# A change to a kernel

A Trainium2 kernel in raw Bass. Each change is traced through the code before it is run; then its result is given, and at the end why.

## The inputs

From the reference program:

~~~python
D_MODEL = 2048
BATCH = 1
SEQ = 256
DEPTH = 1
EPS = 1e-6
HALF_STEP = 0.5
MIX_WIDTH = D_MODEL
A_WIDTH = MIX_WIDTH // 2
A_HEAD_DIM = 128
A_HEADS = A_WIDTH // A_HEAD_DIM
A_CHUNK = 128
B_WIDTH = MIX_WIDTH - A_WIDTH
B_HEAD_DIM = 64
B_HEADS = B_WIDTH // B_HEAD_DIM
B_GROUPS = 2
B_STATE = 128
B_CONV = 4
B_CHUNK = 256
B_CONV_DIM = B_WIDTH + 2 * B_GROUPS * B_STATE
DT_MIN = 0.001
DT_MAX = 0.1
IN_PROJ_DIM = 2 * A_WIDTH + B_WIDTH + B_CONV_DIM + B_HEADS
D_FF = 5504
kernel_name = 'hybrid_gmlp_ssd_macaron_block'
~~~

The reference program's inputs, by name, type and shape:

~~~text
x: float32 [1, 256, 2048]
ffn1_norm_pre: float32 [1, 2048]
ffn1_norm_post: float32 [1, 2048]
ffn1_w_gate: float32 [1, 2048, 5504]
ffn1_w_up: float32 [1, 2048, 5504]
ffn1_w_down: float32 [1, 5504, 2048]
mix_norm_pre: float32 [1, 2048]
mix_norm_post: float32 [1, 2048]
w_in: float32 [1, 2048, 4624]
sgu_norm: float32 [1, 1024]
w_spatial: float32 [1, 8, 128, 128]
b_spatial: float32 [1, 8, 128]
conv_w: float32 [1, 4, 1536]
conv_b: float32 [1, 1536]
dt_bias: float32 [1, 16]
a_log: float32 [1, 16]
d_skip: float32 [1, 16]
ssm_norm: float32 [1, 1024]
w_out: float32 [1, 2048, 2048]
ffn2_norm_pre: float32 [1, 2048]
ffn2_norm_post: float32 [1, 2048]
ffn2_w_gate: float32 [1, 2048, 5504]
ffn2_w_up: float32 [1, 2048, 5504]
ffn2_w_down: float32 [1, 5504, 2048]
~~~

## The kernel

This version passes the check below. Parts that the changes do not touch are left out, as marked.

~~~python
import concourse.bass as bass
from concourse import mybir
from contextlib import ExitStack
F32 = mybir.dt.float32
F32R = mybir.dt.float32r
ACT = mybir.ActivationFunctionType
ALU = mybir.AluOpType
P = 128
EPS = 1e-6
RAW_SLOTS = 4
CHUNK = 16
def hybrid_block(nc, x_in, f1_pre, f1_post, f1_gate, f1_up, f1_down, mix_pre, mix_post, w_in,
                 sgu_norm, w_spatial, b_spatial, conv_w, conv_b, dt_bias, a_log, d_skip, ssm_norm,
                 w_out, f2_pre, f2_post, f2_gate, f2_up, f2_down, out):
    T, D = x_in.shape[1], x_in.shape[2]
    TT = T // P
    KD = D // P
    KF = f1_gate.shape[2] // P
    A_HEADS = w_spatial.shape[1]
    A_WIDTH = A_HEADS * P
    SSM_HEADS = dt_bias.shape[1]
    PAIRS = SSM_HEADS // 2
    B_WIDTH = PAIRS * P
    CONV_TILES = conv_b.shape[1] // P
    TAPS = conv_w.shape[1]
    PAD = TAPS - 1
    GROUPS = (CONV_TILES - PAIRS) // 2
    GROUP_PAIRS = PAIRS // GROUPS
    COL_U, COL_V, COL_Z = 0, A_WIDTH, 2 * A_WIDTH
    COL_CONV = COL_Z + B_WIDTH
    DT_ROW = P - SSM_HEADS
    COL_DT_WINDOW = w_in.shape[2] - P
# ... lines 33 to 35 left out
    W_TILES = 1 + CONV_TILES + A_HEADS + PAIRS + A_HEADS
# ... lines 37 to 47 left out
    PROJ = [("dt", 0, COL_DT_WINDOW)]
    PROJ += [("conv", c, COL_CONV + c * P) for c in range(CONV_TILES)]
    PROJ += [("v", h, COL_V + h * P) for h in range(A_HEADS)]
    PROJ += [("z", q, COL_Z + q * P) for q in range(PAIRS)]
    PROJ += [("u", h, COL_U + h * P) for h in range(A_HEADS)]
# ... lines 53 to 80 stand in the diff
    PARAM_ROWS = [("f1_pre", f1_pre), ("f1_post", f1_post), ("mix_pre", mix_pre), ("mix_post", mix_post),
                  ("f2_pre", f2_pre), ("f2_post", f2_post), ("sgu", sgu_norm), ("ssm", ssm_norm),
# ... lines 83 to 87 left out
    FIRST_ROWS = col
    column["conv_w"] = col
    PARAMS = col + TAPS * CONV_TILES
    assert FIRST_ROWS <= P and TAPS * CONV_TILES <= P
    ctx = ExitStack()
    with ctx:
        at = [(nc.sbuf_base + 31) // 32 * 32]
        def place(name, shape, dtype=F32, offset=None):
            size = 4
            for s in shape[1:]:
                size *= s
            if offset is None:
                offset = at[0]
                at[0] += (size + 31) // 32 * 32
            return nc.alloc_sbuf_tensor_at(name, shape, dtype, offset=offset)
# ... lines 103 to 106 left out
        xg = place("xg", [P, KD, 2 * T], F32R)
# ... lines 108 to 113 left out
        ident = place("ident", [P, P])
        root_table_scratch = place("root_table_scratch", [P, 1])
        ones = place("ones", [P, P])
# ... lines 117 to 131 left out
        x_squares = place("x_squares", [P, KD, T])
        w_rows = place("w_rows", [P, A_HEADS, P])
        assert at[0] <= mixed_end
        decay_group = [place("decay_group0", [P, GROUP_PAIRS, 2, T + P], offset=h_at + 8 * TILE),
                       place("decay_group1", [P, GROUP_PAIRS, 2, T + P], offset=h_at)]
        at[0] = mixed_end
        causal = place("causal", [P, P])
        x_rows = place("x_rows", [P, TT, B_WIDTH])
# ... lines 140 to 146 stand in the diff
        c_state = place("c_state", [P, GROUPS, T])
        proj = place("proj", [P, 2, T])
# ... lines 149 to 152 left out
        u_act = place("u_act", [P, 2, T])
        v_sum = place("v_sum", [P, T])
        y_square = place("y_square", [P, T])
# ... lines 156 to 161 stand in the diff
        a_rows = place("a_rows", [P, SSM_HEADS])
        skip = place("skip", [P, PAIRS])
        dt_raw, dt_abs, dt_exp, dt_one, dt_log, dt_den, dt_zero, dt, dt_a, decay_sum = (
            place(name, HT) for name in ("dt_raw", "dt_abs", "dt_exp", "dt_one", "dt_log", "dt_den",
                                         "dt_zero", "dt", "dt_a", "decay_sum"))
        v_var = place("v_var", [P, TT])
        v_scale = place("v_scale", [P, TT])
        assert at[0] <= h_end, (at[0], h_end)
        x_conv = place("x_conv", [P, PAIRS, T], offset=y_at)
        v_rows = place("v_rows", [P, TT, A_WIDTH], offset=y_at + 4 * PAIRS * T)
# ... lines 172 to 174 left out
        params_nat = place("params_nat", [P, 2, P])
# ... lines 176 to 178 left out
        acc = [psum("acc0", [P, 2, 512]), psum("acc1", [P, 2, 512])]
        bank_turn = psum("bank_turn", [P, 512])
        bank_decay = psum("bank_decay", [P, 512])
        bank_mix = psum("bank_mix", [P, 512])
        bank_sum = psum("bank_sum", [P, 512])
        bank_spread = bank_mix
        bank_gate = bank_decay
        end_banks = [bank_turn, bank_decay, bank_mix, bank_sum]
        def sem(name):
            return ctx.enter_context(nc.semaphore(name))
        raw_loaded = [sem(f"raw_loaded{s}") for s in range(RAW_SLOTS)]
        high_ready, low_ready, high_used, low_used = (
            sem(s) for s in ("high_ready", "low_ready", "high_used", "low_used"))
        low_half_ready, acc_read = sem("low_half_ready"), sem("acc_read")
        scaled_ready, silu_ready, product_ready, h_high_ready, h_ready = (
            sem(s) for s in ("scaled_ready", "silu_ready", "product_ready", "h_high_ready", "h_ready"))
        squares_ready, square_sum_ready = sem("squares_ready"), sem("square_sum_ready")
        row_sums, variance_ready, inverse_ready, root_ready, diag_made, scale_spread = (
            sem(s) for s in ("row_sums", "variance_ready", "inverse_ready", "root_ready", "diag_made",
                             "scale_spread"))
# ... lines 199 to 209 stand in the diff
            sem(s) for s in ("x_turned", "out_turned", "out_copied", "out_copied_act", "stored"))
        mixer_loaded, masks_ready, w_masked = sem("mixer_loaded"), sem("masks_ready"), sem("w_masked")
        proj_ready, conv_started, conv_step, conv_act_ready = (
            sem(s) for s in ("proj_ready", "conv_started", "conv_step", "conv_act_ready"))
        turned, turn_read = sem("turned"), sem("turn_read")
        summed, sum_read = sem("summed"), sem("sum_read")
        gate_summed, gate_read, last_u_ready = sem("gate_summed"), sem("gate_read"), sem("last_u_ready")
        dt_step_dve, dt_step_act, dt_ready, da_ready = (
            sem(s) for s in ("dt_step_dve", "dt_step_act", "dt_ready", "da_ready"))
        diag_ready, decay_spread, decay_clamped, decay_exp, decay_ready, x_dt_ready = (
            sem(s) for s in ("diag_ready", "decay_spread", "decay_clamped", "decay_exp", "decay_ready",
# ... lines 221 to 228 left out
        v_step, v_inverse, v_scale_ready, v_rows_ready = (
            sem(s) for s in ("v_step", "v_inverse", "v_scale_ready", "v_rows_ready"))
        u_ready, ya_step, ya_raw_ready, ya_high_ready, ya_ready = (
            sem(s) for s in ("u_ready", "ya_step", "ya_raw_ready", "ya_high_ready", "ya_ready"))
        block = ctx.enter_context(nc.Block())
        def at_least(eng, s, value):
            if not (isinstance(value, int) and value <= 0):
                eng.wait_ge(s, value)
        def f32(ap):
            return ap.bitcast(F32)
        def spread(ap, shape, *axes):
            for a in axes:
# ... lines 241 to 248 stand in the diff
        def phase(name):
            n0, t0 = first[name]
            return n0, n0 % RAW_SLOTS, t0, t0 % 2
        PRE = {"gate1": 0, "proj": 1, "gate2": 2}
# ... lines 253 to 257 left out
        GROUP = 2
        X_GROUPS = KD // GROUP
        def x_tiles(g):
            return slice(GROUP * g, GROUP * (g + 1))
        @block.sync
        def _(sp):
# ... lines 264 to 267 left out
            def rows(w):
# ... lines 269 to 308 left out
        def _(act):
            def split_high(n, s, blocks):
                s %= RAW_SLOTS
                act.wait_ge(raw_loaded[s], n * 4 + (16 - 4 * s))
                at_least(act, high_used, n - 1)
                at_least(act, low_ready, n - 1)
                act.activation(high[:, s % 2, 0:blocks, :], raw[:, s, 0:blocks, :],
                               ACT.Copy).then_inc(high_ready, 1)
# ... lines 317 to 333 left out
            def result_tile(n_end, t, parity, d, r, gain, split, norm=None):
# ... lines 335 to 341 left out
                act.wait_ge(acc_read, t + 1)
# ... lines 343 to 346 left out
                act.activation(y[:, bass.ds(d, 1), :], total[:].unsqueeze(1), ACT.Copy,
                               scale=gain(d)).then_inc(y_ready, 1)
                if norm is not None and split is not None:
                    split_high(*split)
# ... lines 351 to 363 stand in the diff
                n0, s0, t0, p0 = phase(gate_phase)
                p = PRE[gate_phase]
# ... lines 366 to 375 left out
            def down(which, down_phase, post_name):
                n0, s0, t0, p0 = phase(down_phase)
# ... lines 378 to 389 left out
                with act.Fori(0, KD // 2 - 1) as i:
                    for u in range(2):
                        tile(i * 8 + (n0 + 4 * u), s0, i * 2 + (t0 + u), p0 + u, i * 2 + u,
                             i * 2 + (r0 + u), gain_at, DOWN[0:2])
                for d in (KD - 2, KD - 1):
# ... lines 395 to 410 stand in the diff
            act.dma_start(w_rows[:], w_spatial[0].rearrange("h t s -> t h s")).then_inc(mixer_loaded, 16)
            act.dma_start(b_rows[:].rearrange("p h t -> p (h t)"),
                          b_spatial.rearrange("l h t -> l (h t)").to_broadcast([P, A_HEADS * P])
# ... lines 414 to 420 left out
            def activate(i):
                kind, k, _ = PROJ[i]
# ... lines 423 to 447 left out
            def conv_silu(c):
                act.wait_ge(conv_step, PAD * (c + 1))
                to = (x_conv[:, c, :] if c < PAIRS else b_state[:, c - PAIRS, :]
                      if c < PAIRS + GROUPS else c_state[:, c - PAIRS - GROUPS, :])
                act.activation(to, conv[:], ACT.Silu).then_inc(conv_act_ready, 1)
            def mixer_job(kind, k):
                if kind == "dt_rows":
                    act.wait_ge(turn_read, TURNS.index((kind, k)) + 1)
                    act.activation(dt_abs[:], dt_raw[:], ACT.Abs).then_inc(dt_step_act, 1)
                    act.wait_ge(dt_step_act, 1)
# ... lines 458 to 484 stand in the diff
                                   x_conv[:, qs, :], ACT.Copy).then_inc(yb_high_ready, 1)
                elif kind == "gating":
                    act.wait_ge(ya_raw_ready, k + 1)
                    act.activation(mixed[:, k, 0:T], gated[:], ACT.Copy).then_inc(ya_high_ready, 1)
# ... lines 489 to 503 left out
            n0, s0, t0, p0 = phase("wout")
# ... lines 505 to 521 left out
        def _(dve):
            def split_low(n, s, blocks):
                s %= RAW_SLOTS
                dve.wait_ge(high_ready, n + 1)
                at_least(dve, low_used, n - 1)
                dve.tensor_tensor(low[:, s % 2, 0:blocks, :], raw[:, s, 0:blocks, :],
                                  f32(high[:, s % 2, 0:blocks, :]), ALU.subtract).then_inc(low_ready, 1)
# ... lines 529 to 553 left out
            def scale_diagonal(m):
# ... lines 555 to 560 left out
                for t in range(TT):
                    last = dve.tensor_scalar(scale_diag[:, t, :], ident[:], token_scale[:, t:t + 1], None,
# ... lines 563 to 568 left out
            def scale_y(b, g):
                ys = y[:, x_tiles(g), :]
                dve.tensor_tensor(ys, ys, spread(bank_spread[:, 0:T], [P, GROUP, T], 1),
                                  ALU.mult).then_inc(y_scaled, 1)
# ... lines 573 to 576 left out
            def x_low(p, g):
                for k in range(GROUP * g, GROUP * (g + 1)):
                    dve.wait_ge(xg_high_ready, KD * p + k + 1)
                    dve.scalar_tensor_tensor(xg[:, k, T:2 * T], x[:, k, :], param(GAIN[p], k),
                                             f32(xg[:, k, 0:T]), ALU.mult,
# ... lines 582 to 592 stand in the diff
                                      x_squares[:, 4 * c:4 * c + 4, :], ALU.add
                                      ).then_inc(x_square_sum_ready, 1)
# ... lines 595 to 606 left out
            def ffn(which, gate_phase, down_phase):
                n0, s0, t0, p0 = phase(gate_phase)
# ... lines 609 to 616 left out
                n0, s0, t0, p0 = phase(down_phase)
# ... lines 618 to 626 left out
                with dve.Fori(0, KD // 2 - 1) as i:
                    for u in range(2):
                        tile(i * 8 + (n0 + 4 * u), s0, i * 2 + (t0 + u), p0 + u, i * 2 + (r0 + u),
                             DOWN[0:2])
# ... lines 631 to 653 stand in the diff
            n0, s0, t0, p0 = phase("proj")
            def conv_taps(c):
# ... lines 656 to 666 left out
            def mixer_job(kind, k):
                if kind == "dt_rows":
                    dve.wait_ge(turned, TURNS.index((kind, k)) + 1)
# ... lines 670 to 678 stand in the diff
                    dt_chain(dve.tensor_scalar(dt_zero[:], dt_den[:], 0.0, None, ALU.is_equal))
                    dt_chain(dve.tensor_tensor(dt_den[:], dt_den[:], dt_zero[:], ALU.add))
                    dt_chain(dve.reciprocal(dt_den[:], dt_den[:]))
                elif kind == "dt":
# ... lines 683 to 685 left out
                    dt_chain(dve.tensor_tensor(dt_log[:], dt_log[:], dt_exp[:], ALU.mult))
                    dve.scalar_tensor_tensor(dt[:], dt_raw[:], 0.0, dt_log[:], ALU.max,
                                             ALU.add).then_inc(dt_ready, 1)
# ... lines 689 to 698 stand in the diff
                    dve.tensor_copy(decay_sum[:], sums).then_inc(sum_read, 1)
                elif kind == "scores":
                    dve.wait_ge(summed, SUMS.index((kind, k)) + 1)
                    dve.tensor_tensor(scores[:, k, 0:P], bank_sum[:, 0:P], causal[:], ALU.mult)
                    dve.tensor_copy(scores[:, k, P:T], bank_sum[:, P:T])
                    dve.tensor_tensor(scores[:, k, T:T + P], bank_sum[:, T:T + P], causal[:],
                                      ALU.mult).then_inc(sum_read, 1)
                elif kind == "decay":
                    dve.wait_ge(decay_spread, k + 1)
                    decay = decay_group[k // GROUP_PAIRS][:, k % GROUP_PAIRS]
                    for e in range(2):
                        for t, to, source in ((0, slice(0, T), slice(e * T, (e + 1) * T)),
                                              (1, slice(T, T + P), slice(e * T + P, (e + 1) * T))):
                            last = dve.tensor_scalar(decay[:, e, to], bank_decay[:, source],
# ... lines 713 to 715 left out
                elif kind == "masked":
                    decay = decay_group[k // GROUP_PAIRS][:, k % GROUP_PAIRS]
                    dve.wait_ge(decay_exp, k // 2 + 1)
                    dve.tensor_tensor(decay, decay,
                                      spread(scores[:, k // GROUP_PAIRS, :], [P, 2, T + P], 1),
                                      ALU.mult).then_inc(decay_ready, 1)
                elif kind == "mix":
                    dve.wait_ge(ssm_out, k + 1)
                    dve.scalar_tensor_tensor(x_conv[:, k, :], x_conv[:, k, :], skip[:, k:k + 1],
                                             bank_mix[:, 0:T], ALU.mult, ALU.add).then_inc(ssm_read, 1)
                elif kind == "v_norm":
                    dve.wait_ge(summed, SUMS.index((kind, k)) + 1)
                    dve.tensor_scalar(v_var[:], bank_sum[:, 0:TT], 1.0 / A_WIDTH, EPS, ALU.mult,
# ... lines 729 to 734 stand in the diff
                                          ALU.mult).then_inc(v_rows_ready, 1)
                elif kind == "group_norm":
                    dve.wait_ge(summed, SUMS.index((kind, k)) + 1)
                    dve.tensor_scalar(group_var[:], bank_sum[:, 0:T], 1.0 / (GROUP_PAIRS * P), EPS,
# ... lines 739 to 762 stand in the diff
                                      ALU.subtract).then_inc(ya_ready, 1)
            for i, (kind, k, _) in enumerate(PROJ):
# ... lines 765 to 769 left out
                dve.tensor_tensor(gate_up[:, i % 2, :], acc[accumulator][:, bank, 0:T], low_half[:, 0, :],
                                  ALU.add).then_inc(acc_read, 1)
# ... lines 772 to 786 left out
            n0, s0, t0, p0 = phase("wout")
# ... lines 788 to 800 left out
            for g in range(4):
                dve.wait_ge(out_turned, 2 * g + 1)
                dve.tensor_copy(out_nat[:, 0, g * 512:(g + 1) * 512],
# ... lines 804 to 810 stand in the diff
            pool.affine_select(out=ident[:], in_=ident[:], pattern=[[-1, P]], compare_op=ALU.not_equal,
                               fill=1.0, base=0, channel_multiplier=1).then_inc(consts_ready, 1)
# ... lines 813 to 819 left out
            def add_residual(b):
                for g in range(X_GROUPS):
# ... lines 822 to 833 stand in the diff
            n0, s0, t0, p0 = phase("proj")
            pool.wait_ge(row_sums, 3)
# ... lines 836 to 860 left out
            def square_v(k):
                pool.wait_ge(v_act_ready, k + 1)
                pool.tensor_tensor(v_square[:], v_act[:, k % 2, :], v_act[:, k % 2, :],
                                   ALU.mult).then_inc(v_square_ready, 1)
                pool.wait_ge(v_square_ready, k + 1)
                if k == 0:
                    pool.tensor_copy(v_sum[:], v_square[:]).then_inc(v_sum_ready, 1)
                else:
# ... lines 869 to 877 stand in the diff
                    to = conv_in[:, k % 2, PAD:PAD + T]
                else:
                    if i >= 2 and PROJ[i - 2][0] in ACTIVATED:
                        pool.wait_ge(ACTIVATED[PROJ[i - 2][0]], PROJ[i - 2][1] + 1)
                    to = proj[:, i % 2, :]
                pool.tensor_tensor(to, gate_up[:, i % 2, :], pre_scale[:], ALU.mult).then_inc(proj_ready, 1)
                before, kb, _ = PROJ[i - 1]
# ... lines 885 to 887 left out
                    square_v(kb)
# ... lines 889 to 897 stand in the diff
                        for t in range(TT):
                            rows = x_rows[:, t, q * P:(q + 1) * P].rearrange("p (e d) -> p e d", e=2)
                            pool.tensor_tensor(rows, rows, spread(dt[:, 2 * q:2 * q + 2, t], [P, 2, 64], 2),
                                               ALU.mult).then_inc(x_dt_ready, 1)
# ... lines 902 to 907 left out
        def _(pe):
            def chunk(n, s, blocks, moving, k0, bank, start, stop, order=None, wait_for=None,
                      between=None):
                order = order or list(range(blocks))
                pe.wait_ge(high_ready, n + 1)
                for b in order:
                    if wait_for is not None:
                        wait_for(k0 + b)
                    last = pe.matmul(bank, high[:, s % 2, b, :], moving[:, k0 + b, :],
                                     start=start and b == order[0], stop=False)
                last.then_inc(high_used, 1)
                if between is not None:
                    between()
                pe.wait_ge(low_ready, n + 1)
                for b in order:
                    last = pe.matmul(bank[:, 0:T], low[:, s % 2, b, :], moving[:, k0 + b, 0:T],
                                     start=False, stop=stop and b == order[-1])
                last.then_inc(low_used, 1)
            def first_chunks(n, s, p, banks):
                pe.wait_ge(high_ready, n + 2)
                pe.wait_ge(low_ready, n + 2)
                for k in range(KD):
                    pe.wait_ge(xg_ready, KD * p + k + 1)
                    ends = k == KD - 1
                    for c in range(2):
                        last = pe.matmul(banks[c], high[:, (s + c) % 2, k, :], xg[:, k, :],
                                         start=(k == 0), stop=False)
                        if ends:
                            last.then_inc(high_used, 1)
                    for c in range(2):
                        last = pe.matmul(banks[c][:, 0:T], low[:, (s + c) % 2, k, :], xg[:, k, 0:T],
                                         start=False, stop=ends)
                        if ends:
                            last.then_inc(low_used, 1)
# ... lines 942 to 963 left out
            def hidden_tile(n, s, t, parity, norm=None):
# ... lines 965 to 970 left out
                chunk(n + 1, s + 1, KD, xg, 0, bank[:, 1, :], True, True)
            def ffn(which, gate_phase, down_phase):
# ... lines 973 to 979 stand in the diff
                    for u in (1, 2):
                        hidden_tile(i * 4 + (n0 + 2 * u), s0 + 2 * u, i * 2 + (t0 + u), p0 + u)
                for j in REST:
                    hidden_tile(n0 + 2 * j, s0 + 2 * j, t0 + j, p0 + j)
                n0, s0, t0, p0 = phase(down_phase)
# ... lines 985 to 990 left out
                with pe.Fori(0, KD // 2) as i:
                    for u in range(2):
                        tile(i * 8 + (n0 + 4 * u), i * 2 + (t0 + u), p0 + u)
                post_norm(2 * which)
            def transpose(to, source):
# ... lines 996 to 1010 stand in the diff
                                         x_nat[:, t, (GROUP * g + k) * P:(GROUP * g + k + 1) * P])
                last.then_inc(x_turned, 1)
# ... lines 1013 to 1019 stand in the diff
                    pe.wait_ge(variance_ready, 3)
                else:
                    pe.wait_ge(sum_read, n)
# ... lines 1023 to 1029 stand in the diff
                    elif kind == "x_rows":
                        pe.wait_ge(conv_act_ready, k + 1)
                        source = x_conv[:, k, :]
                    else:
# ... lines 1034 to 1046 stand in the diff
                    pe.wait_ge(da_ready, 1)
                    pe.wait_ge(masks_ready, 3)
# ... lines 1049 to 1053 left out
                elif kind == "scores":
                    sum_begins(job)
                    pe.wait_ge(conv_act_ready, CONV_TILES)
                    pe.matmul(bank_sum[:, 0:T], b_state[:, k, 0:P], c_state[:, k, :], start=True, stop=True)
                    pe.matmul(bank_sum[:, T:T + P], b_state[:, k, P:T], c_state[:, k, P:T], start=True,
                              stop=True).then_inc(summed, 1)
# ... lines 1060 to 1066 stand in the diff
                    pe.wait_ge(decay_ready, k + 1)
                    pe.wait_ge(x_dt_ready, TT * (k + 1))
                    at_least(pe, ssm_read, k)
                    for e in range(2):
                        rows, head = slice(64 * e, 64 * e + 64), slice(k * P + 64 * e, k * P + 64 * e + 64)
                        pe.matmul(bank_mix[rows, 0:T], x_rows[:, 0, head], decay[:, e, 0:T], start=True,
                                  stop=False)
                        last = pe.matmul(bank_mix[rows, P:T], x_rows[:, 1, head], decay[:, e, T:T + P],
                                         start=False, stop=True)
                    last.then_inc(ssm_out, 1)
                elif kind == "v_norm":
                    sum_begins(job)
                    pe.wait_ge(v_sum_ready, A_HEADS)
                    for t in range(TT):
                        last = pe.matmul(bank_sum[:, t:t + 1], v_sum[:, t * P:(t + 1) * P], ones[:, 0:1],
                                         start=True, stop=True)
                    last.then_inc(summed, 1)
                elif kind == "group_norm":
                    sum_begins(job)
# ... lines 1086 to 1092 stand in the diff
                    else:
                        pe.wait_ge(gate_read, k)
                    for c in range(TT):
                        last = pe.matmul(bank_gate[:, c * P:(c + 1) * P], v_rows[:, c, k * P:(k + 1) * P],
                                         w_cols[:, k, :], start=True, stop=True)
                    last.then_inc(gate_summed, 1)
            n0, s0, t0, p0 = phase("proj")
            pe.wait_ge(acc_read, t0)
            def bank_of(i):
                accumulator, bank = proj_acc(i)
                return acc[accumulator][:, bank, :]
# ... lines 1104 to 1110 stand in the diff
                        spread_scale(2)
                for job in JOBS[i]:
                    mixer_job(*job)
            n0, s0, t0, p0 = phase("wout")
            order = list(range(A_HEADS, KD)) + list(range(A_HEADS))
            def mixed_ready(k):
                if k == order[0]:
                    pe.wait_ge(yb_ready, GROUPS)
                if k == 0:
                    pe.wait_ge(ya_ready, A_HEADS - 1)
                if k == A_HEADS - 1:
                    pe.wait_ge(ya_ready, A_HEADS)
            with pe.Fori(0, KD // 4) as i:
                for u in range(4):
                    at_least(pe, acc_read, i * 4 + (t0 + u - 1))
                    chunk(i * 4 + (n0 + u), s0 + u, KD, mixed, 0, acc[(p0 + u) % 2][:, 0, :], True, True,
                          order=order, wait_for=mixed_ready)
# ... lines 1128 to 1134 stand in the diff
                        pe.wait_ge(y_scaled, 3 * X_GROUPS)
                    if n == 3:
# ... lines 1137 to 1139 left out
                    for k in range(4):
                        last = transpose(end_banks[n % 4][:, k * P:(k + 1) * P],
                                         x[:, 4 * g + k, t * P:(t + 1) * P])
                    last.then_inc(out_turned, 1)
# ... lines 1144 to 1147 left out
def kernel(**inputs):
# ... lines 1149 to 1157 left out
    shape = inputs["x"].shape
# ... lines 1159 to 1162 left out
~~~

## The check

Each version is built for the chip and then run in the instruction-level simulator with its race detector on. The run must end, and the outputs must be finite and agree with the reference within bounds. A version can fail by a data race, a semaphore race, a deadlock, NaN or inf, wrong values, a read of memory that it has not written, or a refusal by the build. The simulator fills memory that was never written with NaN and refuses most reads of bytes that still belong to an earlier tile.

## Change 1, to the kernel above

~~~diff
--- before.py
+++ after.py
@@ -53,28 +53,35 @@
     AT = {(kind, index): i for i, (kind, index, _) in enumerate(PROJ)}
     JOBS = {i: [] for i in range(W_TILES)}
     JOBS[3] += [("dt_rows", 0)]
-    JOBS[4] += [("spatial_w", 0), ("dt_log", 0)]
-    JOBS[5] += [("spatial_w", 1)]
+    JOBS[4] += [("dt_plus_one", 0)]
+    JOBS[5] += [("dt_log", 0)]
     JOBS[6] += [("dt", 0)]
-    JOBS[7] += [("decay_sum", 0)]
+    JOBS[8] += [("decay_sum", 0)]
     for c in range(PAIRS):
         JOBS[AT["conv", c] + 5] += [("x_rows", c)]
+    V_NORM_AT = AT["v", A_HEADS - 1] + 2
     for h in range(A_HEADS):
         JOBS[AT["v", h] + 1] += [("v_rows", h)]
-        JOBS[AT["u", h]] += [("gating", h)]
+        JOBS[AT["u", h]] += [("gate_sum", h)]
+        JOBS[min(AT["u", h] + 1, W_TILES - 1)] += [("gating", h)]
+        if h % 2 == 1:
+            JOBS[V_NORM_AT + h // 2] += [("spatial_w", h // 2)]
+    for step in range(3):
+        JOBS[V_NORM_AT + step] += [(("v_norm", "v_root", "v_scale")[step], 0)]
     SCORES_AT = AT["conv", CONV_TILES - 1] + 2
     for g in range(GROUPS):
         JOBS[SCORES_AT + g] += [("scores", g)]
-        JOBS[AT["z", (g + 1) * GROUP_PAIRS - 1] + 2] += [("group_norm", g)]
-    JOBS[AT["v", A_HEADS - 1] + 2] += [("v_norm", 0)]
+        for step in range(3):
+            JOBS[AT["z", (g + 1) * GROUP_PAIRS - 1] + 2 + step] += [
+                (("group_norm", "group_root", "group_low")[step], g)]
     for q in range(PAIRS):
-        diag_at = 7 + 3 * (q // 2) + q % 2
+        diag_at = 8 + 3 * (q // 2) + q % 2
         JOBS[diag_at] += [("diag", q)]
-        JOBS[diag_at + 1] += [("decay", q)]
+        JOBS[diag_at + 2] += [("decay", q)]
         if q % 2 == 1:
-            JOBS[diag_at + 2] += [("decay_exp", q // 2)]
-        JOBS[SCORES_AT + 1 + q] += [("masked", q)]
-        JOBS[SCORES_AT + 2 + q] += [("mix", q)]
+            JOBS[diag_at + 3] += [("decay_exp", q // 2)]
+        JOBS[SCORES_AT + 2 + q] += [("masked", q)]
+        JOBS[SCORES_AT + 4 + q] += [("mix", q)]
     JOB_ORDER = [job for i in range(W_TILES) for job in JOBS[i]]
     TURNS = [j for j in JOB_ORDER if j[0] in ("dt_rows", "spatial_w", "x_rows", "v_rows")]
     SUMS = [j for j in JOB_ORDER if j[0] in ("decay_sum", "scores", "v_norm", "group_norm")]
@@ -140,7 +147,7 @@
         w_cols = place("w_cols", [P, A_HEADS, P])
         b_rows = place("b_rows", [P, A_HEADS, P])
         scores = place("scores", [P, GROUPS, T + P])
-        diag = place("diag", [P, 2, TT, P])
+        diag = place("diag", [P, 2, 2, TT, P])
         conv_in = place("conv_in", [P, 2, T + 8])
         conv = place("conv", [P, T])
         b_state = place("b_state", [P, GROUPS, T])
@@ -156,6 +163,7 @@
         y_sum = place("y_sum", [P, GROUPS, T])
         group_var = place("group_var", [P, T])
         group_scale = place("group_scale", [P, T])
+        gate = place("gate", [P, 2, T])
         gated = place("gated", [P, T])
         HT = [P, SSM_HEADS, TT]
         dt_bias_rows = place("dt_bias_rows", [P, SSM_HEADS])
@@ -199,11 +207,12 @@
         pre_scale_ready = sem("pre_scale_ready")
         y_ready, y_scaled, x_ready = sem("y_ready"), sem("y_scaled"), sem("x_ready")
         xg_high_ready, xg_ready = sem("xg_high_ready"), sem("xg_ready")
-        x_squares_ready, last_squares_ready, x_square_sum_ready = (
-            sem(s) for s in ("x_squares_ready", "last_squares_ready", "x_square_sum_ready"))
+        x_squares_ready, pool_squares_ready, x_square_sum_ready = (
+            sem(s) for s in ("x_squares_ready", "pool_squares_ready", "x_square_sum_ready"))
+        x_copied_dve, x_copied_act = sem("x_copied_dve"), sem("x_copied_act")
         x_loaded = [sem(f"x_loaded{q}") for q in range(4)]
-        consts_ready, params_cleared, params_loaded, params_turned, params_ready = (
-            sem(s) for s in ("consts_ready", "params_cleared", "params_loaded",
+        consts_ready, params_loaded, params_turned, params_ready = (
+            sem(s) for s in ("consts_ready", "params_loaded",
                              "params_turned", "params_ready"))
         root_table = sem("root_table")
         x_turned, out_turned, out_copied, out_copied_act, stored = (
@@ -241,8 +250,11 @@
                 ap = ap.unsqueeze(a)
             return ap.to_broadcast(shape)
         def proj_acc(i):
-            last = W_TILES - 1
-            return (phase("proj")[3] + last + last // 2 - i // 2) % 2, i % 2
+            following = phase("wout")[3]
+            return [(1 - following, 0), (following, 1), (following, 0)][(W_TILES - 1 - i) % 3]
+        def turn_bank(job):
+            spare = acc[1 - phase("wout")[3]][:, 1, :]
+            return (bank_turn, spare)[TURNS.index(job) % 2][:, 0:2 * P]
         def param(name, index):
             c = column[name] + index
             return params[:, c:c + 1]
@@ -351,13 +363,29 @@
             def root(m, scale):
                 act.wait_ge(inverse_ready, m + 1)
                 act.activation(token_scale[:], token_inverse[:], ACT.Sqrt, scale=scale).then_inc(root_ready, 1)
+            def copy_input(g):
+                if g == 0:
+                    act.wait_ge(params_ready, 1)
+                if g % 2 == 1:
+                    act.wait_ge(x_turned, g + 1)
+                    act.activation(x[:, x_tiles(g), :],
+                                   end_banks[g % 4][:].rearrange("p (k t) -> p k t", k=GROUP),
+                                   ACT.Copy).then_inc(x_copied_act, 1)
+                    act.wait_ge(x_copied_act, g // 2 + 1)
+                else:
+                    act.wait_ge(x_copied_dve, g // 2 + 1)
             def pre_norm(p):
                 for g in range(X_GROUPS):
-                    act.wait_ge(x_ready, X_GROUPS * p + g + 1)
+                    if p == 0:
+                        copy_input(g)
+                    else:
+                        act.wait_ge(x_ready, X_GROUPS * (p - 1) + g + 1)
                     for k in range(GROUP * g, GROUP * (g + 1)):
                         act.activation(xg[:, k, 0:T], x[:, k, :], ACT.Copy,
                                        scale=param(GAIN[p], k)).then_inc(xg_high_ready, 1)
-                    if 0 < g:
+                    if p == 0 and g >= X_GROUPS - 2:
+                        split_high(g - (X_GROUPS - 2), g - (X_GROUPS - 2), CHUNK)
+                    if p > 0 and g > 0:
                         act.activation(x_squares[:, x_tiles(g - 1), :], x[:, x_tiles(g - 1), :],
                                        ACT.Square).then_inc(x_squares_ready, 1)
             def ffn(which, gate_phase, down_phase, post_name):
@@ -395,16 +423,12 @@
                     after = DOWN[0:2] if d < KD - 1 else None if which == 1 else [CHUNK, CHUNK]
                     tile(n0 + 4 * d, s0, t0 + d, p0 + d, d, r0 + d, gain_at, after,
                          (b, POST[b][2]) if d == KD - 1 else None)
-            act.wait_ge(params_cleared, 1)
             for name, vector in PARAM_ROWS:
                 c, rows = column[name], vector.shape[1] // P
                 act.dma_start(params_nat[c:c + rows, 0, :],
                               vector[0].rearrange("(j p) -> j p", p=P)).then_inc(params_loaded, 16)
             act.dma_start(params_nat[0:TAPS * CONV_TILES, 1, :],
                           conv_w[0].rearrange("k (j p) -> (k j) p", p=P)).then_inc(params_loaded, 16)
-            split_high(0, 0, CHUNK)
-            split_high(1, 1, CHUNK)
-            act.wait_ge(params_ready, 1)
             ffn(0, "gate1", "down1", "f1_post")
             pre_norm(1)
             n0, s0, t0, p0 = phase("proj")
@@ -458,27 +482,28 @@
                     act.activation(dt_exp[:], dt_abs[:], ACT.Exp, scale=-1.0).then_inc(dt_step_act, 1)
                     act.wait_ge(mixer_loaded, 6 * 16)
                     act.activation(a_rows[:], a_rows[:], ACT.Exp).then_inc(dt_step_act, 1)
-                elif kind == "dt":
+                elif kind == "dt_log":
                     act.wait_ge(dt_step_dve, 1)
                     act.activation(dt_log[:], dt_one[:], ACT.Ln).then_inc(dt_step_act, 1)
-                elif kind in ("x_rows", "v_rows"):
-                    n = TURNS.index((kind, k))
-                    act.wait_ge(turned, n + 1)
-                    to = x_rows if kind == "x_rows" else v_rows
-                    act.activation(to[:, :, k * P:(k + 1) * P],
-                                   bank_turn[:, 0:TT * P].rearrange("p (t d) -> p t d", t=TT),
+                elif kind in ("x_rows", "v_rows", "spatial_w"):
+                    act.wait_ge(turned, TURNS.index((kind, k)) + 1)
+                    to = (x_rows[:, :, k * P:(k + 1) * P] if kind == "x_rows" else
+                          v_rows[:, :, k * P:(k + 1) * P] if kind == "v_rows" else
+                          w_cols[:, 2 * k:2 * k + 2, :])
+                    act.activation(to, turn_bank((kind, k)).rearrange("p (t d) -> p t d", t=2),
                                    ACT.Copy).then_inc(turn_read, 1)
                 elif kind == "decay_exp":
                     act.wait_ge(decay_clamped, 2 * k + 2)
                     pairs = decay_group[2 * k // GROUP_PAIRS]
                     q = 2 * k % GROUP_PAIRS
                     act.activation(pairs[:, q:q + 2], pairs[:, q:q + 2], ACT.Exp).then_inc(decay_exp, 1)
-                elif kind == "v_norm":
+                elif kind == "v_root":
                     act.wait_ge(v_inverse, 1)
                     act.activation(v_scale[:], v_var[:], ACT.Sqrt).then_inc(v_scale_ready, 1)
-                elif kind == "group_norm":
+                elif kind == "group_root":
                     act.wait_ge(group_inverse, k + 1)
                     act.activation(group_scale[:], group_var[:], ACT.Sqrt).then_inc(group_scale_ready, 1)
+                elif kind == "group_low":
                     act.wait_ge(yb_normed, GROUP_PAIRS * (k + 1))
                     qs = slice(k * GROUP_PAIRS, (k + 1) * GROUP_PAIRS)
                     act.activation(mixed[:, PAIRS + k * GROUP_PAIRS:PAIRS + (k + 1) * GROUP_PAIRS, 0:T],
@@ -582,11 +607,13 @@
                                              ALU.subtract).then_inc(xg_ready, 1)
             def add_squares(p):
                 for c in range(1, 4):
-                    if c < 3:
-                        dve.wait_ge(x_squares_ready, (X_GROUPS - 1) * p + 2 * c + 2)
+                    if p == 0:
+                        dve.wait_ge(pool_squares_ready, 2 * c + 2)
+                    elif c < 3:
+                        dve.wait_ge(x_squares_ready, (X_GROUPS - 1) * (p - 1) + 2 * c + 2)
                     else:
-                        dve.wait_ge(x_squares_ready, (X_GROUPS - 1) * (p + 1))
-                        dve.wait_ge(last_squares_ready, p + 1)
+                        dve.wait_ge(x_squares_ready, (X_GROUPS - 1) * p)
+                        dve.wait_ge(pool_squares_ready, X_GROUPS + p)
                     if c > 1:
                         dve.wait_ge(x_square_sum_ready, 3 * p + c - 1)
                     dve.tensor_tensor(x_squares[:, 0:4, :], x_squares[:, 0:4, :],
@@ -631,23 +658,21 @@
                 for d in (KD - 2, KD - 1):
                     after = DOWN[0:2] if d < KD - 1 else None if which == 1 else [CHUNK, CHUNK]
                     tile(n0 + 4 * d, s0, t0 + d, p0 + d, r0 + d, after, d == KD - 1)
-            split_low(0, 0, CHUNK)
-            split_low(1, 1, CHUNK)
             dve.wait_ge(params_turned, 1)
             dve.tensor_copy(params[:, 0:FIRST_ROWS], bank_sum[:, 0:FIRST_ROWS])
             dve.tensor_copy(params[:, FIRST_ROWS:PARAMS],
                             bank_sum[:, P:P + PARAMS - FIRST_ROWS]).then_inc(params_ready, 1)
+            dve.wait_ge(params_ready, 1)
             for g in range(X_GROUPS):
-                dve.wait_ge(x_turned, g + 1)
-                dve.tensor_copy(x[:, x_tiles(g), :],
-                                end_banks[g % 4][:].rearrange("p (k t) -> p k t", k=GROUP)
-                                ).then_inc(x_ready, 1)
-                if g == 0:
-                    dve.wait_ge(params_ready, 1)
-                dve.wait_ge(x_ready, g + 1)
-                if g > 0:
-                    x_low(0, g - 1)
-            x_low(0, X_GROUPS - 1)
+                if g % 2 == 0:
+                    dve.wait_ge(x_turned, g + 1)
+                    dve.tensor_copy(x[:, x_tiles(g), :],
+                                    end_banks[g % 4][:].rearrange("p (k t) -> p k t", k=GROUP)
+                                    ).then_inc(x_copied_dve, 1)
+                    dve.wait_ge(x_copied_dve, g // 2 + 1)
+                x_low(0, g)
+            split_low(0, 0, CHUNK)
+            split_low(1, 1, CHUNK)
             add_squares(0)
             ffn(0, "gate1", "down1")
             update(0)
@@ -670,9 +695,9 @@
                     dve.wait_ge(mixer_loaded, 6 * 16)
                     dve.tensor_tensor(
                         dt_raw[:],
-                        bank_turn[:, 0:TT * P].rearrange("p (t d) -> p d t", t=TT)[:, DT_ROW:P, :],
+                        turn_bank((kind, k)).rearrange("p (t d) -> p d t", t=TT)[:, DT_ROW:P, :],
                         spread(dt_bias_rows[:], HT, 2), ALU.add).then_inc(turn_read, 1)
-                elif kind == "dt_log":
+                elif kind == "dt_plus_one":
                     dve.wait_ge(dt_step_act, 2)
                     dt_chain(dve.tensor_scalar(dt_one[:], dt_exp[:], 1.0, None, ALU.add))
                     dt_chain(dve.tensor_scalar(dt_den[:], dt_one[:], -1.0, None, ALU.add))
@@ -689,10 +714,6 @@
                     dve.wait_ge(dt_ready, 1)
                     dve.scalar_tensor_tensor(dt_a[:], dt[:], -1.0, spread(a_rows[:], HT, 2), ALU.mult,
                                              ALU.mult).then_inc(da_ready, 1)
-                elif kind == "spatial_w":
-                    dve.wait_ge(turned, TURNS.index((kind, k)) + 1)
-                    dve.tensor_copy(w_cols[:, 4 * k:4 * k + 4, :],
-                                    bank_turn[:].rearrange("p (h t) -> p h t", h=4)).then_inc(turn_read, 1)
                 elif kind == "decay_sum":
                     dve.wait_ge(summed, SUMS.index((kind, k)) + 1)
                     sums = bank_sum[:, 0:TT * SSM_HEADS].rearrange("p (t h) -> p h t", t=TT)
@@ -729,6 +750,7 @@
                                       ALU.add).then_inc(sum_read, 1)
                     dve.wait_ge(sum_read, SUMS.index((kind, k)) + 1)
                     dve.reciprocal(v_var[:], v_var[:]).then_inc(v_inverse, 1)
+                elif kind == "v_scale":
                     dve.wait_ge(v_scale_ready, 1)
                     for t in range(TT):
                         dve.tensor_scalar(v_rows[:, t, :], v_rows[:, t, :], v_scale[:, t:t + 1], None,
@@ -739,24 +761,28 @@
                                       ALU.mult, ALU.add).then_inc(sum_read, 1)
                     dve.wait_ge(sum_read, SUMS.index((kind, k)) + 1)
                     dve.reciprocal(group_var[:], group_var[:]).then_inc(group_inverse, 1)
+                elif kind == "group_root":
                     dve.wait_ge(group_scale_ready, k + 1)
                     for q in range(k * GROUP_PAIRS, (k + 1) * GROUP_PAIRS):
                         dve.scalar_tensor_tensor(x_conv[:, q, :], x_conv[:, q, :], param("ssm", q),
                                                  group_scale[:], ALU.mult, ALU.mult).then_inc(yb_normed, 1)
+                elif kind == "group_low":
                     dve.wait_ge(yb_high_ready, k + 1)
                     qs = slice(k * GROUP_PAIRS, (k + 1) * GROUP_PAIRS)
                     ks = slice(A_HEADS + k * GROUP_PAIRS, A_HEADS + (k + 1) * GROUP_PAIRS)
                     dve.tensor_tensor(mixed[:, ks, T:2 * T], x_conv[:, qs, :], f32(mixed[:, ks, 0:T]),
                                       ALU.subtract).then_inc(yb_ready, 1)
-                elif kind == "gating":
+                elif kind == "gate_sum":
                     dve.wait_ge(gate_summed, k + 1)
-                    at_least(dve, ya_ready, k)
-                    dve.tensor_tensor(gated[:].rearrange("p (c t) -> p c t", c=TT),
+                    at_least(dve, ya_raw_ready, k - 1)
+                    dve.tensor_tensor(gate[:, k % 2, :].rearrange("p (c t) -> p c t", c=TT),
                                       bank_gate[:, 0:T].rearrange("p (c t) -> p c t", c=TT),
                                       spread(b_rows[:, k, :], [P, TT, P], 1), ALU.add).then_inc(gate_read, 1)
+                elif kind == "gating":
                     dve.wait_ge(gate_read, k + 1)
                     dve.wait_ge(u_ready, k + 1)
-                    dve.tensor_tensor(gated[:], gated[:], u_act[:, k % 2, :],
+                    at_least(dve, ya_ready, k)
+                    dve.tensor_tensor(gated[:], gate[:, k % 2, :], u_act[:, k % 2, :],
                                       ALU.mult).then_inc(ya_raw_ready, 1)
                     dve.wait_ge(ya_high_ready, k + 1)
                     dve.tensor_tensor(mixed[:, k, T:2 * T], gated[:], f32(mixed[:, k, 0:T]),
@@ -804,7 +830,6 @@
                                 end_banks[(2 * g) % 4][:]).then_inc(out_copied, 1)
         @block.gpsimd
         def _(pool):
-            pool.memset(params_nat[:], 0.0).then_inc(params_cleared, 1)
             pool.memset(ones[:], 1.0).then_inc(consts_ready, 1)
             pool.memset(ident[:], 0.0).then_inc(consts_ready, 1)
             pool.wait_ge(consts_ready, 2)
@@ -822,12 +847,15 @@
                     pool.wait_ge(y_scaled, X_GROUPS * b + g + 1)
                     xs = x[:, x_tiles(g), :]
                     pool.tensor_tensor(xs, xs, y[:, x_tiles(g), :], ALU.add).then_inc(x_ready, 1)
+            def group_squares(g):
+                xs = x[:, x_tiles(g), :]
+                pool.tensor_tensor(x_squares[:, x_tiles(g), :], xs, xs, ALU.mult).then_inc(pool_squares_ready, 1)
             def last_squares(p):
-                pool.wait_ge(x_ready, X_GROUPS * (p + 1))
-                xs = x[:, x_tiles(X_GROUPS - 1), :]
-                pool.tensor_tensor(x_squares[:, x_tiles(X_GROUPS - 1), :], xs, xs,
-                                   ALU.mult).then_inc(last_squares_ready, 1)
-            last_squares(0)
+                pool.wait_ge(x_ready, X_GROUPS * p)
+                group_squares(X_GROUPS - 1)
+            for g in range(X_GROUPS):
+                pool.wait_ge((x_copied_dve, x_copied_act)[g % 2], g // 2 + 1)
+                group_squares(g)
             sum_squares(0)
             add_residual(0)
             last_squares(1)
@@ -869,9 +897,7 @@
                     pool.tensor_tensor(v_sum[:], v_sum[:], v_square[:], ALU.add).then_inc(v_sum_ready, 1)
                 pool.wait_ge(v_sum_ready, k + 1)
             ACTIVATED = {"v": v_act_ready, "z": z_ready, "u": u_ready}
-            for i, (kind, k, _) in enumerate(PROJ):
-                if i == W_TILES - 1:
-                    break
+            for i, (kind, k, _) in enumerate(PROJ[:-1]):
                 pool.wait_ge(acc_read, t0 + i + 1)
                 if kind == "conv":
                     at_least(pool, conv_step, PAD * (k - 1))
@@ -889,9 +915,9 @@
                 for job, q in JOBS[i]:
                     if job == "diag":
                         pool.wait_ge(sum_read, SUMS.index(("decay_sum", 0)) + 1)
-                        at_least(pool, decay_spread, q)
+                        at_least(pool, decay_spread, q - 1)
                         shape = [P, 2, TT, P]
-                        pool.tensor_tensor(diag[:], spread(ident[:], shape, 1, 1),
+                        pool.tensor_tensor(diag[:, q % 2], spread(ident[:], shape, 1, 1),
                                            spread(decay_sum[:, 2 * q:2 * q + 2, :], shape, 3),
                                            ALU.mult).then_inc(diag_ready, 1)
                         pool.wait_ge(turn_read, TURNS.index(("x_rows", q)) + 1)
@@ -973,7 +999,12 @@
                 n0, s0, t0, p0 = phase(gate_phase)
                 p = PRE[gate_phase]
                 at_least(pe, acc_read, t0 - 1)
-                first_chunks(n0, s0, p, [acc[p0][:, 0, :], acc[p0][:, 1, :]])
+                if p == 0:
+                    for c in range(2):
+                        chunk(n0 + c, s0 + c, KD, xg, 0, acc[p0][:, c, :], True, True,
+                              wait_for=lambda k: pe.wait_ge(xg_ready, k + 1))
+                else:
+                    first_chunks(n0, s0, p, [acc[p0][:, 0, :], acc[p0][:, 1, :]])
                 hidden_tile(n0 + 2, s0 + 2, t0 + 1, p0 + 1, norm=p)
                 hidden_tile(n0 + 4, s0 + 4, t0 + 2, p0 + 2)
                 with pe.Fori(1, PAIR_ROUNDS) as i:
@@ -996,15 +1027,17 @@
                 return pe.transpose(to, source, ident[:])
             pe.wait_ge(consts_ready, 3)
             pe.wait_ge(params_loaded, 16 * (len(PARAM_ROWS) + 1))
-            for r in range(2):
-                last = transpose(bank_sum[:, r * P:(r + 1) * P], params_nat[:, r, :])
+            for r, rows in ((0, FIRST_ROWS), (1, PARAMS - FIRST_ROWS)):
+                last = pe.transpose(bank_sum[:, r * P:r * P + rows], params_nat[0:rows, r, :],
+                                    ident[0:rows, 0:rows])
             last.then_inc(params_turned, 1)
             for g in range(X_GROUPS):
                 if g % 2 == 0:
                     pe.wait_ge(x_loaded[g // 2], 16)
                 if g == 3:
                     pe.wait_ge(params_ready, 1)
-                at_least(pe, x_ready, g - 3)
+                if g >= 4:
+                    pe.wait_ge((x_copied_dve, x_copied_act)[g % 2], (g - 4) // 2 + 1)
                 for k in range(GROUP):
                     for t in range(TT):
                         last = transpose(end_banks[g % 4][:, k * T + t * P:k * T + (t + 1) * P],
@@ -1013,7 +1046,8 @@
             ffn(0, "gate1", "down1")
             def turn_begins(job):
                 n = TURNS.index(job)
-                at_least(pe, turn_read, n)
+                at_least(pe, turn_read, n - 1)
+                return turn_bank(job)
             def sum_begins(job):
                 n = SUMS.index(job)
                 if n == 0:
@@ -1023,7 +1057,7 @@
             def mixer_job(kind, k):
                 job = (kind, k)
                 if kind in ("dt_rows", "x_rows", "v_rows"):
-                    turn_begins(job)
+                    to = turn_begins(job)
                     if kind == "dt_rows":
                         pe.wait_ge(proj_ready, 1)
                         source = proj[:, 0, :]
@@ -1034,13 +1068,13 @@
                         pe.wait_ge(v_gain_ready, k + 1)
                         source = v_gain[:, k % 2, :]
                     for t in range(TT):
-                        last = transpose(bank_turn[:, t * P:(t + 1) * P], source[:, t * P:(t + 1) * P])
+                        last = transpose(to[:, t * P:(t + 1) * P], source[:, t * P:(t + 1) * P])
                     last.then_inc(turned, 1)
                 elif kind == "spatial_w":
-                    turn_begins(job)
+                    to = turn_begins(job)
                     pe.wait_ge(w_masked, 1)
-                    for a in range(4):
-                        last = transpose(bank_turn[:, a * P:(a + 1) * P], w_rows[:, 4 * k + a, :])
+                    for a in range(2):
+                        last = transpose(to[:, a * P:(a + 1) * P], w_rows[:, 2 * k + a, :])
                     last.then_inc(turned, 1)
                 elif kind == "decay_sum":
                     sum_begins(job)
@@ -1060,7 +1094,7 @@
                 elif kind == "decay":
                     pe.wait_ge(diag_ready, k + 1)
                     at_least(pe, decay_clamped, k)
-                    pe.matmul(bank_decay[:], ones[:], diag[:].rearrange("p e t l -> p (e t l)"),
+                    pe.matmul(bank_decay[:], ones[:], diag[:, k % 2].rearrange("p e t l -> p (e t l)"),
                               start=True, stop=True).then_inc(decay_spread, 1)
                 elif kind == "mix":
                     decay = decay_group[k // GROUP_PAIRS][:, k % GROUP_PAIRS]
@@ -1086,7 +1120,7 @@
                     pe.wait_ge(y_sum_ready, GROUP_PAIRS * (k + 1))
                     pe.matmul(bank_sum[:, 0:T], ones[:], y_sum[:, k, :], start=True,
                               stop=True).then_inc(summed, 1)
-                elif kind == "gating":
+                elif kind == "gate_sum":
                     pe.wait_ge(v_rows_ready, TT)
                     if k == 0:
                         pe.wait_ge(decay_clamped, PAIRS)
@@ -1104,7 +1138,7 @@
             first_chunks(n0, s0, 1, [bank_of(0), bank_of(1)])
             for i in range(W_TILES):
                 if i > 1:
-                    pe.wait_ge(acc_read, t0 + i - 3)
+                    pe.wait_ge(acc_read, t0 + i - 2)
                     chunk(n0 + i, s0 + i, KD, xg, 0, bank_of(i), True, True,
                           between=(lambda: pre_sums(1)) if i == 2 else None)
                     if i == 2:
@@ -1128,7 +1162,7 @@
             post_norm(1)
             ffn(1, "gate2", "down2")
             for g in range(4):
-                pe.wait_ge(x_ready, 3 * X_GROUPS + 2 * (g + 1))
+                pe.wait_ge(x_ready, 2 * X_GROUPS + 2 * (g + 1))
                 for t in range(TT):
                     n = 2 * g + t
                     if n == 2:
~~~

### Trace

1. Hunks in order.
- JOBS: dt, norm and gating jobs split into steps; `spatial_w` moved to V_NORM_AT; diag, decay, masked, mix shifted.
- `diag` gains two slots; new tile `gate`.
- Semaphores: `pool_squares_ready`, `x_copied_dve`, `x_copied_act` added; `params_cleared` removed.
- `proj_acc` rotates over three banks; `turn_bank` alternates `bank_turn` and a spare acc bank.
- ACT: `copy_input`, `pre_norm`, moved `split_high`; copies out of `turn_bank`; `v_root`, `group_root`, `group_low`.
- DVE: `add_squares` counts, even x copies, `v_scale`, `group_*`, `gate_sum`/`gating`.
- POOL: memset of `params_nat` removed, `group_squares`, diag slot.
- PE: chunked first tile, partial parameter transposes, `turn_read` n-1, `acc_read` t0+i-2, final `x_ready` count.

2. Indices. A_HEADS=8, PAIRS=8, CONV_TILES=12, W_TILES=37. conv c sits at 1+c, v h at 13+h, z q at 21+q, u h at 29+h. V_NORM_AT=22, SCORES_AT=14. x_rows at 6..13, v_rows at 14..21, spatial_w at 22..25. TURNS: dt_rows 0, x_rows 1..8, v_rows 9..16, spatial_w 17..20. Diag at 8, 9, 11, 12, 14, 15, 17, 18; decay two later (10..20); decay_exp at 12, 15, 18, 21. Masked at 16..23, mix at 18..25. Group jobs at 26..28 and 30..32; gate_sum at 29..36; gating at 30..36, 36.

3. Accumulators. With f the wout parity, proj uses (1-f,0), (f,1), (f,0), and the spare is (1-f,1): four distinct banks. Tile i reuses the bank of i-3; `acc_read >= t0+i-2` covers tiles up to i-3. Tiles 0 and 1 give 36%3=0 and 35%3=2, different banks. Tile 36 uses (1-f,0), and wout's first tile uses (f,0), last held by tile 34; its wait `t0+u-1` covers tiles through 35. Spare use before proj is behind `pe.wait_ge(acc_read, t0)`. The ring holds.

4. Turn banks. PE waits `turn_read >= n-1`, meaning turns 0..n-2 read, which frees the bank of parity n. Increment order: turn 0 comes from DVE, turns 1..20 from ACT. Can value 1 be met by turn 1 before turn 0? ACT's dt_rows job waits `turn_read >= 1` at JOBS[3], before its x_rows copy at JOBS[6], so the order is fixed. `w_cols[:, 2k:2k+2, :]` is [P,2,128] and matches the rearranged 256 columns.

5. Who orders `w_cols` before gate_sum? ACT writes the last pair (heads 6, 7) at JOBS[25]. PE gate_sum waits `v_rows_ready` (DVE, JOBS[24]), `decay_clamped` or `gate_read`, none of them after that copy. PE's tile 29 waits `acc_read` for tile 26, by DVE after mix 7 at JOBS[25]. Heads 0 to 5: PE's turns 19 and 20 wait `turn_read` 18 and 19, covering turns 17 and 18; turns 19 and 20 remain (heads 4..7). Every later chunk waits `high_ready`, and gate_sum 4 follows tile 33. `high_ready` comes from an ACT instruction issued after the JOBS[25] copy. DVE's group_low 0 at JOBS[28] also waits `yb_high_ready` from ACT's JOBS[28], and PE's gate_sum 4 waits `gate_read >= 4` from DVE's JOBS[32]. These chains pass through later ACT completions only, with no wait on `turn_read` 20 or 21 printed. The Trainium skill, "PSUM — Partial Sum Buffer", states the ScalarE queue is strict FIFO; it does not state completion order for ScalarE. ACT's projection loop is left out. This point stays open.

6. Diag ring. POOL writes slot q%2 after `decay_spread >= q-1`, so decay q-2 has read it. Diag 2 (11) needs decay 0 (10); diag 3 (12) needs decay 1 (11). POOL also waits x_rows q's `turn_read`, at 6+q, no later than diag q. PE decay k waits `decay_clamped >= k`. No cycle. Masked k needs decay_exp k//2: k=6 at 22 against 21. Mix 0 at 18 follows masked 0 at 16.

7. `bank_gate` is `bank_decay`; gate_sum 0 waits `decay_clamped >= 8`. Slot `gate[k%2]` is written after `ya_raw_ready >= k-1`, covering gating k-2. JOBS[36] order: h=6 appends gating 6, then h=7 appends gate_sum 7 and gating 7. At JOBS[30]: gating 0, then gate_sum 1. `gated` waits `ya_ready >= k`, which follows ACT's read through `ya_high_ready`. Consistent.

8. Group norm. Group 0 runs 26..28, group 1 at 30..32. DVE writes `group_var` for group 1 after its group_root 0 waited `group_scale_ready >= 1`. ACT rewrites `group_scale` after `group_inverse >= 2`, and after waiting `yb_normed >= 4` in group_low 0. Both directions are ordered. v_norm, v_root, v_scale at 22, 23, 24 chain through `v_inverse` and `v_scale_ready`. DVE's in-place scaling of `v_rows` needs ACT's copy of turn 16: PE's spatial_w 0 at JOBS[22] waits `turn_read >= 16`, only turns 0..15. The v_norm matmul follows in that job and feeds DVE. `v_scale_ready` comes from ACT's v_root, later on ACT than the turn 16 copy, and ACT waited nothing on that copy. Before the change, v_rows 7 was the last turn with no later wait either, and the scaling waited the same `v_scale_ready`; that shows the detector accepts this chain, which also bears on step 5.

9. Input copies. Even g: DVE, banks 0 and 2; odd g: ACT, banks 1 and 3. PE at g>=4 waits the copier of g-4. g=3 writes `bank_sum` after `params_ready`. `x_low` reads x for odd g after `xg_high_ready`, whose activation follows ACT's wait on `x_copied_act`. `pool_squares_ready`: 8 for p=0, then 9, 10, matching `X_GROUPS + p`. `x_squares_ready` now gives 7 per p>0. `x_ready` counts 8 per residual; the third spans 17..24, and `16 + 2(g+1)` ends at 24.

10. Start-up order. PE's chunk 0 waits `high_ready >= 1`, issued at ACT's g=6; ACT's g needs transposes and DVE copies, and at g=6 and g=7 `split_high` also waits `raw_loaded`. DVE's copy of g=2 follows `x_low(0,1)`, needing ACT g=1, already possible. `split_low(0)`, `(1)` follow. No cycle. Whether unprinted lines in `ffn` (366-375, 609-616), `update` or `sum_squares` wait on `x_ready` is not visible.

11. Parameters. Each transpose reads only `rows` partitions: FIRST_ROWS loaded rows, and PARAMS-FIRST_ROWS = 48 conv rows, both DMA-written. Output [128, rows] matches input [rows,128] with a rows×rows identity, and DVE copies exactly those columns. No unwritten byte is read.

12. Space. `diag` adds 2048 bytes and `gate` 2048 bytes, under `assert at[0] <= h_end`. The sizes behind `h_end` are left out, so the total cannot be formed.

13. Weighing. No printed line yields a certain fault: counts, rings and job order agree. The riskiest new access is PE's read of `w_cols` heads 4..7, ordered only by `pe.wait_ge(gate_read, k)` through DVE's `yb_high_ready` wait on a later ACT instruction; if that chain is not accepted, a data race comes first. The 4 KiB growth is the second risk. The forecast is a pass.

Verdict before the run: it passes the check (chance of passing: 66 in 100).

### Result

The version passed the check.

## Why change 1 passed

A near version failed with a data race:

~~~text
PsumBankConflict: PSUM bank conflict (core 0): PE WRITE(bank_turn) and the earlier Activation READ(bank_turn) both use PSUM bank 4, partitions 0-31, and nothing orders them: the earlier instruction is Activation instruction #422 and engine PE is only synchronized with Activation instructions through #415.
Prior Instruction I-941 : ACT Activation wait:S[turned]>=2 out=[dt.float32@x_rows_73_set:[[2048, 128], [1024, 2], [1, 128]]] in=[dt.float32@bank_turn_set+256:[[512, 128], [1, 256]], 0, 1, 0] func=ActivationFunctionType.Copy  update:S[turn_read]++1
[cut]
~~~

From that version to this one:

~~~diff
--- before.py
+++ after.py
@@ -251,9 +251,9 @@
             return ap.to_broadcast(shape)
         def proj_acc(i):
-            last = W_TILES - 1
-            return (phase("proj")[3] + last + last // 2 - i // 2) % 2, i % 2
-        def turn_half(job):
-            half = TURNS.index(job) % 2
-            return bank_turn[:, half * 2 * P:(half + 1) * 2 * P]
+            following = phase("wout")[3]
+            return [(1 - following, 0), (following, 1), (following, 0)][(W_TILES - 1 - i) % 3]
+        def turn_bank(job):
+            spare = acc[1 - phase("wout")[3]][:, 1, :]
+            return (bank_turn, spare)[TURNS.index(job) % 2][:, 0:2 * P]
         def param(name, index):
             c = column[name] + index
@@ -491,5 +491,5 @@
                           v_rows[:, :, k * P:(k + 1) * P] if kind == "v_rows" else
                           w_cols[:, 2 * k:2 * k + 2, :])
-                    act.activation(to, turn_half((kind, k)).rearrange("p (t d) -> p t d", t=2),
+                    act.activation(to, turn_bank((kind, k)).rearrange("p (t d) -> p t d", t=2),
                                    ACT.Copy).then_inc(turn_read, 1)
                 elif kind == "decay_exp":
@@ -696,5 +696,5 @@
                     dve.tensor_tensor(
                         dt_raw[:],
-                        turn_half((kind, k)).rearrange("p (t d) -> p d t", t=TT)[:, DT_ROW:P, :],
+                        turn_bank((kind, k)).rearrange("p (t d) -> p d t", t=TT)[:, DT_ROW:P, :],
                         spread(dt_bias_rows[:], HT, 2), ALU.add).then_inc(turn_read, 1)
                 elif kind == "dt_plus_one":
@@ -1048,5 +1048,5 @@
                 n = TURNS.index(job)
                 at_least(pe, turn_read, n - 1)
-                return turn_half(job)
+                return turn_bank(job)
             def sum_begins(job):
                 n = SUMS.index(job)
@@ -1139,5 +1139,5 @@
             for i in range(W_TILES):
                 if i > 1:
-                    pe.wait_ge(acc_read, t0 + i - 3)
+                    pe.wait_ge(acc_read, t0 + i - 2)
                     chunk(n0 + i, s0 + i, KD, xg, 0, bank_of(i), True, True,
                           between=(lambda: pre_sums(1)) if i == 2 else None)
~~~

The riskiest place is the transpose ring. `turn_begins` now waits only `at_least(pe, turn_read, n - 1)`, so PE may write turn n while turn n-1 is still being read.

The deciding rule comes from the Trainium skill, "PSUM — Partial Sum Buffer": two engines on one bank and quadrant collide even at different addresses. The message applies the same rule.

The line that keeps this right is `(bank_turn, spare)[TURNS.index(job) % 2]`. Neighbouring turns land in different banks, and a bank is rewritten only after turn n-2 is read. The spare `acc[1 - following][:, 1, :]` is free because `proj_acc` now rotates over three banks. Tile i reuses the bank of tile i-3, which `acc_read >= t0 + i - 2` covers.

The near version's `turn_half` put both slots in `bank_turn`. I-941 waits `turned>=2` and reads `bank_turn_set+256`, so it is turn 1, the copy for x_rows 0. The PE write is not printed. The waits single out turn 2, at columns 0 to 255: it waited only `turn_read >= 1`, met by DVE's read of turn 0, while turn 3 and later wait for 2 or more, which includes turn 1.

For ACT writes such as `w_cols`, the message's wording "synchronized with Activation instructions through #415" indicates that the checker counts a later ACT instruction as covering earlier ones. The chip case is not run.

The trace in hindsight. Steps 3 and 4 decided it: four distinct banks and the `turn_read` n-1 wait.

Step 5 says "Heads 0 to 5". Turns 17 and 18 hold heads 0 to 3. Step 5 also says that none of PE's gate_sum waits comes after the last `w_cols` copy. `gate_read` does: DVE raises it from JOBS[29] on, after its wait on `yb_high_ready` from ACT's JOBS[28], as the step itself shows later. Step 13 calls that chain the only one, but DVE's waits on `group_scale_ready` and `ya_high_ready` also lead from later ACT jobs to `gate_read`.

Step 8 closed on the earlier kernel's behaviour and missed a printed chain. In JOBS[23], PE waits `turn_read >= 17` for turn 18, covering turn 16, then runs mix 5. DVE waits `ssm_out >= 6` there, before `v_scale` at 24.

Steps 5, 10 and 12 rested on left-out lines. The pass settles the space limit, the unseen `x_ready` waits, and the checker's acceptance of the `w_cols` chain. It does not settle that chain on the chip.

To carry over. When a PSUM slot is double-buffered and the writer's wait is loosened by one, check that the two slots are in different banks (or quadrants), not two column ranges of one bank. If the second bank is taken from an accumulator ring, recount that ring's reuse wait.
